# A change to a kernel

A Trainium2 kernel in raw Bass. Each change is traced through the code before it is run; then its result is given, and at the end why.

## The inputs

From the reference program:

~~~python
D_MODEL = 1024
BATCH = 1
SEQ = 1024
DEPTH = 1
CHUNK = 64
Q_BLOCK = 128
SB_HEAD_DIM = 64
SB_HEADS = (D_MODEL // 2) // SB_HEAD_DIM
SB_WIDTH = SB_HEADS * SB_HEAD_DIM
GLA_HEADS = 4
GLA_DV = (D_MODEL // 2) // GLA_HEADS
GLA_DK = GLA_DV // 2
GLA_VWIDTH = GLA_HEADS * GLA_DV
GLA_KWIDTH = GLA_HEADS * GLA_DK
GLA_GATE_RANK = 16
GLA_TAU = 16.0
MIX_WIDTH = SB_WIDTH + GLA_VWIDTH
D_FF = 2816
CONV_WIDTH = 3
N_MOD = 6
EPS = 1e-6
IN_SPLITS = (SB_WIDTH, SB_WIDTH, SB_WIDTH,
             GLA_KWIDTH, GLA_KWIDTH, GLA_VWIDTH,
             GLA_VWIDTH, GLA_GATE_RANK)
IN_WIDTH = sum(IN_SPLITS)
HEAD_DIM = 64
SWA_HEADS = 8
SWA_KV_HEADS = 2
SWA_WINDOW = 128
DSA_HEADS = 8
DSA_KV_RANK = 128
IDX_HEADS = 8
IDX_DIM = 64
IDX_TOPK_MAX = 256
DSA_QBLOCK = 128
REL_BUCKETS = 32
REL_MAX_DIST = 128
N_SELF_HEADS = SWA_HEADS + DSA_HEADS
MEM_LEN = 256
MEM_HEADS = 4
MEM_HEAD_DIM = D_MODEL // MEM_HEADS
D_FF_2 = 4 * D_MODEL
DN_ALPHA = (2.0 * DEPTH) ** 0.25
LN_EPS = 1e-5
def setup_inputs(seed=0):
    out = dict(first_inputs(seed))
    for name, value in second_inputs(seed + 1).items():
        if name != "x":
            out[name + "_2"] = value
    return out
def setup_inputs(seed=0):
    import zlib
    import numpy as np
    out = dict(_drawn_inputs(seed))
    spreads = {}
    factors = {'g_gla_out': 6.221,
     'g_norm2': 3.825,
     'b_conv': 7.446,
     'ln_emb_b_2': 4.741,
     'b_in_2': 8.0,
     'swa_sinks_2': 59.432,
     'dsa_kv_norm_g_2': 8.0,
     'idx_k_ln_g_2': 8.0,
     'idx_k_ln_b_2': 8.0,
     'b_o_2': 6.518,
     'ln1_b_2': 5.226,
     'xa_bq_2': 64.0,
     'xa_bkv_2': 8.0,
     'xa_bo_2': 6.676,
     'ln2_b_2': 5.478,
     'b_up_2': 8.0,
     'b_down_2': 8.0,
     'ln3_b_2': 5.589}
    for name, (base, spread) in spreads.items():
        noise = np.random.default_rng([zlib.crc32(name.encode()), seed]).standard_normal(out[name].shape)
        drawn = base * np.exp(spread * noise) if base else spread * noise
        out[name] = __import__('jax').numpy.asarray(drawn.astype(out[name].dtype))
    for name, factor in factors.items():
        out[name] = (out[name] * factor).astype(out[name].dtype)
    return out
~~~

## The kernel

This version passes the check below. Parts that the changes do not touch are left out, as marked.

~~~python
from contextlib import ExitStack
import numpy as np
import concourse.bass as bass
from concourse import mybir
from concourse.alu_op_type import AluOpType as ALU
F = mybir.dt.float32
R = mybir.dt.float32r
U32 = mybir.dt.uint32
I32 = mybir.dt.int32
BF = mybir.dt.bfloat16
ACT = mybir.ActivationFunctionType
AX = mybir.AxisListType.X
ds = bass.ds
P = 128
S = 1024
D = 1024
NT = S // P
KT = D // P
CW = 256
# ... lines 20 to 30 left out
SWA_HEADS, SWA_GROUP = 8, 4
DSA_HEADS, DC = 8, 128
TOPK = 256
BUCKETS, MAX_DIST = 32, 128
MEM, MEM_HEADS, MEM_HD = 256, 4, 256
BAND = 384
class Kernel:
    def __init__(self, nc, ctx, dram):
        self.nc, self.ctx, self.dram = nc, ctx, dram
        self.named, self.used_sems = {}, []
        self.psum = ctx.enter_context(nc.psum_tensor("psum", [P, 8 * 512], F))
# ... lines 42 to 47 stand in the diff
        names = ("w_loaded", "w_hi_done", "w_ready", "lin_mm", "lin_evac", "lin_stored")
        self.wsem = {n: [self.sem(f"{n}{s}") for s in range(2)] for n in names}
        self.wbase = {n: [0, 0] for n in names}
        self.next_slot = 0
        self.used_sems = []
    def sb(self, ctx, name, shape, dt=F):
        self.named[name] = self.named.get(name, 0) + 1
        if self.named[name] > 1:
            name = f"{name}_{self.named[name]}"
        return ctx.enter_context(self.nc.sbuf_tensor(name, shape, dt))
    def sem(self, name):
# ... lines 59 to 64 stand in the diff
        self.used_sems = []
    def is_dram(self, ap):
        return len(ap.shape) == 1
    def scratch(self, name, shape):
        return self.nc.dram_tensor(name, shape, F, kind="Internal").ap()
def rows(ap, n=P):
    return ap.rearrange("(a n) -> a n", a=1).broadcast_to([n, ap.shape[0]])
def looped(e, n, body, peel=1):
# ... lines 73 to 76 left out
    elif n > peel + 1:
        with e.Fori(peel, n) as i:
            body(i)
def setup(k):
    nc = k.nc
    made = k.sem("ident_made")
    with nc.Block() as block:
        @block.gpsimd
        def _(pool):
            pool.memset(k.ident[:, :], 0.0).then_inc(made, 1)
            pool.wait_ge(made, 1)
            pool.affine_select(out=k.ident[:, :], in_=k.ident[:, :], compare_op=ALU.not_equal,
                               fill=1.0, base=0, pattern=[[-1, P]], channel_multiplier=1).then_inc(made, 1)
            pool.wait_ge(made, 2)
# ... lines 91 to 99 left out
def modulation(k, mod):
    nc, d = k.nc, k.dram
    n = 6 * D // CW
    with ExitStack() as c:
# ... lines 104 to 108 left out
        ones = k.sb(c, "ada_ones", [P, P])
        c_in, b_in, silu, bc, ones_made = (k.sem("ada_" + x) for x in ("c_in", "b_in", "silu", "bcast", "ones"))
        loaded = [k.sem(f"ada_loaded{s}") for s in range(NS)]
        used = [k.sem(f"ada_used{s}") for s in range(NS)]
        evac = [k.sem(f"ada_evac{s}") for s in range(NS)]
        with nc.Block() as block:
# ... lines 115 to 124 left out
            def _(pool):
                pool.memset(ones[:, :], 1.0).then_inc(ones_made, 1)
# ... lines 127 to 131 left out
            def _(pe):
# ... lines 133 to 136 left out
                        pe.wait_ge(evac[s], i)
                        for t in range(KT):
                            mm = pe.matmul(k.bank[s][:, 0:CW], cb[:, t, :], w[s][:, t * CW:(t + 1) * CW],
                                           start=t == 0, stop=t == KT - 1)
                        mm.then_inc(used[s], 1)
# ... lines 142 to 147 stand in the diff
                    dve.tensor_scalar(cb[:, t, :], ones[:, :], csig[:, t:t + 1], None, ALU.mult).then_inc(bc, 1)
                dve.wait_ge(b_in, 16)
                def body(i):
                    for s in range(NS):
# ... lines 152 to 161 left out
def turn(k, name, src, hh, hl, n_tiles=NT, ahead=None):
    nc = k.nc
    NB = 4
    with ExitStack() as c:
        y = [k.sb(c, f"{name}_y{s}", [P, D]) for s in range(NB)]
        loaded = [k.sem(f"{name}_loaded{s}") for s in range(NB)]
        turned, hi, lo = (k.sem(f"{name}_{x}") for x in ("turned", "hi", "lo"))
        with nc.Block() as block:
            @block.sync
            def _(sp):
                for i in range(n_tiles):
                    if i >= NB:
                        sp.wait_ge(turned, 2 * (i - NB + 1))
                    sp.dma_start(y[i % NB][:, :], src[i * P:(i + 1) * P, :]).then_inc(loaded[i % NB], 16)
# ... lines 176 to 182 left out
            def _(pe):
                for n in range(2 * n_tiles):
                    i, half = n // 2, n % 2
                    pe.wait_ge(loaded[i % NB], 16 * (i // NB + 1))
                    if n >= 8:
                        pe.wait_ge(lo, n - 7)
                    for j in range(4):
                        t = half * 4 + j
                        mm = pe.transpose(k.bank[n % 8][:, j * P:(j + 1) * P], y[i % NB][:, t * P:(t + 1) * P],
# ... lines 192 to 194 left out
            def _(act):
                if ahead:
                    ahead.early(act, "hi", min(1, ahead.early_done["load"]))
                for n in range(2 * n_tiles):
                    i, half = n // 2, n % 2
                    act.wait_ge(turned, n + 1)
                    act.activation(hh[:, half * 4:half * 4 + 4, i * P:(i + 1) * P],
# ... lines 202 to 205 left out
            def _(dve):
                for n in range(2 * n_tiles):
                    i, half = n // 2, n % 2
                    dst = (slice(None), slice(half * 4, half * 4 + 4), slice(i * P, (i + 1) * P))
                    dve.wait_ge(hi, n + 1)
                    dve.tensor_tensor(hl[dst], k.bank[n % 8][:, :].rearrange("p (a b) -> p a b", a=4),
                                      hh[dst].bitcast(F), ALU.subtract).then_inc(lo, 1)
                dve.wait_ge(lo, 2 * n_tiles)
def norm(k, name, kind, gain, shift, hh=None, hl=None, out=None, ahead=None):
    nc = k.nc
    into_x = out is None and not (hh is not None and kind == "rms")
# ... lines 217 to 231 stand in the diff
        if k.is_dram(gain):
            g_rows = k.sb(c, f"{name}_g", [P, D])[:, :]
            n_rows += 1
        if shift is not None and k.is_dram(shift):
            s_rows = k.sb(c, f"{name}_s", [P, D])[:, :]
            n_rows += 1
        stored = [sem(f"stored{s}") for s in range(NB)] if out is not None else None
        turned, hi, lo = (sem(x) for x in ("turned", "hi", "lo")) if hh is not None else (None,) * 3
        target = lambda i: k.x[:, i, :] if into_x else y[i % NB][:, :]
        with nc.Block() as block:
            @block.sync
            def _(sp):
                if k.is_dram(gain):
                    sp.dma_start(g_rows, rows(gain)).then_inc(rows_in, 16)
                if shift is not None and k.is_dram(shift):
                    sp.dma_start(s_rows, rows(shift)).then_inc(rows_in, 16)
                if ahead:
                    ahead.early(sp, "load", 2)
                if out is not None:
                    for i in range(NT):
                        sp.wait_ge(ready, i + 1)
                        sp.dma_start(out[i * P:(i + 1) * P, :], y[i % NB][:, :]).then_inc(stored[i % NB], 16)
                    for s in range(NB):
                        sp.wait_ge(stored[s], 16 * (NT // NB))
            @block.gpsimd
            def _(pool):
                pool.memset(eps[:, :], EPS if kind == "rms" else LN_EPS).then_inc(eps_made, 1)
                if ahead:
                    ahead.early(pool, "lo", 1)
                if shift is not None:
                    pool.wait_ge(rows_in, 16 * n_rows)
                    for i in range(NT):
                        pool.wait_ge(scaled, i + 1)
                        pool.tensor_tensor(target(i), target(i), s_rows, ALU.add).then_inc(ready, 1)
                if ahead:
                    ahead.early(pool, "lo", 2)
            @block.scalar
            def _(act):
# ... lines 270 to 280 stand in the diff
                                       ACT.Copy).then_inc(hi, 1)
                if ahead:
                    ahead.early(act, "hi", 2)
# ... lines 284 to 297 stand in the diff
                dve.wait_ge(std_done, 1)
                dve.reciprocal(rstd[:, :], std[:, :]).then_inc(rstd_done, 1)
                dve.wait_ge(rstd_done, 1)
                dve.wait_ge(rows_in, 16 * n_rows)
                def scale(i):
                    if not into_x and i >= NB:
                        if hh is not None:
# ... lines 305 to 319 stand in the diff
                    dve.wait_ge(hi, n + 1)
                    dve.tensor_tensor(hl[dst], k.bank[n % 8][:, :].rearrange("p (a b) -> p a b", a=4),
                                      hh[dst].bitcast(F), ALU.subtract).then_inc(lo, 1)
                scale(0)
                for i in range(NT):
                    if i + 1 < NT:
                        scale(i + 1)
# ... lines 327 to 332 stand in the diff
                    dve.wait_ge(ready, NT)
            if hh is not None:
                @block.tensor
                def _(pe):
                    for n in range(2 * NT):
                        i, half = n // 2, n % 2
                        pe.wait_ge(ready, i + 1)
                        if n >= 8:
                            pe.wait_ge(lo, n - 7)
                        for j in range(4):
                            t = half * 4 + j
                            mm = pe.transpose(k.bank[n % 8][:, j * P:(j + 1) * P],
                                              target(i)[:, t * P:(t + 1) * P], k.ident[:, :])
                        mm.then_inc(turned, 1)
class Linear:
    def __init__(self, k, w, n, kind, hh=None, hl=None, width=CW, tokens=S, banks=None):
        self.k, self.w, self.n, self.kind, self.hh, self.hl = k, w, n, kind, hh, hl
        self.width, self.tokens = width, tokens
        self.banks = (2 * tokens // S if tokens == S else 0) * 2 if kind == "T" else tokens // (2 * P)
# ... lines 352 to 359 left out
        for s in range(2):
            uses = self.uses[s] = (n + 1 - (s ^ self.s0)) // 2
            for name, step in (("w_loaded", 16), ("w_hi_done", 1), ("w_ready", 1), ("lin_mm", self.banks),
                               ("lin_evac", self.banks)):
                k.wbase[name][s] += step * uses
    def at(self, name, s, count):
        return self.k.wsem[name][s], self.base[name][s] + count
# ... lines 367 to 379 left out
    def load(self, sp, c, i, s):
        if not self.own("load", c):
            return
        sp.wait_ge(*self.at("w_ready", s, i))
        sp.dma_start(self.k.w_raw[s][:, 0:KT * self.width], self.w[c, :, :]).then_inc(self.k.wsem["w_loaded"][s], 16)
    def hi(self, act, c, i, s):
        if not self.own("hi", c):
            return
        act.wait_ge(*self.at("w_loaded", s, 16 * i + 16))
        act.wait_ge(*self.at("lin_mm", s, self.banks * i))
# ... lines 390 to 392 left out
    def lo(self, pool, c, i, s):
        if not self.own("lo", c):
            return
        pool.wait_ge(*self.at("w_hi_done", s, i + 1))
# ... lines 397 to 406 left out
    def products(self, pe):
        k, W, T = self.k, self.width, self.tokens
        def step(c, i, s):
            pe.wait_ge(*self.at("w_ready", s, i + 1))
            pe.wait_ge(*self.at("lin_evac", s, self.banks * i))
            wh, wl = k.w_hi[s], k.w_lo[s]
            for b in range(self.banks):
                if self.kind == "T" and T == S:
                    f, half = b // 2, b % 2
# ... lines 416 to 434 left out
def project(k, name, lin, dst, bias=None, ahead=None):
    nc = k.nc
    n, kind, width = lin.n, lin.kind, lin.width
    with ExitStack() as c:
        stage = [k.sb(c, f"{name}_stage{s}", [P, 8 * width]) for s in range(2)]
        bias_in = k.sem(f"{name}_bias_in")
        stored = [k.sem(f"{name}_stored{s}") for s in range(2)]
        if bias is not None:
            bt = k.sb(c, f"{name}_bias", [P, 2 * n] if kind == "T" else [P, n * width])
        with nc.Block() as block:
# ... lines 445 to 491 left out
            def _(dve):
                if bias is not None:
                    dve.wait_ge(bias_in, 16)
                def step(c, i, s):
                    reached(dve, stored[s], 16 * i)
                    for b in range(4):
                        dve.wait_ge(*lin.at("lin_mm", s, 4 * i + b + 1))
                        if kind == "T":
                            dst_, src = stage[s][:, 512 * b:512 * b + 512], lin.out(s, b)[:, :]
# ... lines 501 to 504 left out
                            e.then_inc(k.wsem["lin_evac"][s], 1)
                        elif bias is None:
                            dve.tensor_copy(stage[s][:, 2 * b * width:2 * (b + 1) * width],
                                            lin.out(s, b)[:, 0:2 * width]).then_inc(k.wsem["lin_evac"][s], 1)
                        else:
# ... lines 510 to 513 left out
                            e.then_inc(k.wsem["lin_evac"][s], 1)
                lin.chunks(dve, step)
def scaled_residual(k, dve, brow, done):
    for i in range(NT):
        dve.scalar_tensor_tensor(out=k.x[:, i, :], in0=k.x[:, i, :], scalar=ALPHA, in1=brow,
                                 op0=ALU.mult, op1=ALU.add).then_inc(done, 1)
    dve.wait_ge(done, NT)
def project_residual(k, name, lin, gate=None, bias=None, ahead=None):
    nc, n = k.nc, lin.n
    with ExitStack() as c:
        scaled, bias_in, gated = (k.sem(f"{name}_{x}") for x in ("scaled", "bias_in", "gated"))
        brow = k.sb(c, f"{name}_bias", [P, D]) if bias is not None else None
        tmp = k.sb(c, f"{name}_gated", [P, 2, CW])
        with nc.Block() as block:
            @block.sync
            def _(sp):
                if bias is not None:
                    sp.dma_start(brow[:, :], rows(bias)).then_inc(bias_in, 16)
# ... lines 532 to 548 left out
            def _(dve):
                if bias is not None:
                    dve.wait_ge(bias_in, 16)
                    scaled_residual(k, dve, brow[:, :], scaled)
                def step(c, i, s):
                    for b in range(4):
                        dve.wait_ge(*lin.at("lin_mm", s, 4 * i + b + 1))
                        for j in range(2):
                            src = lin.out(s, b)[:, j * CW:(j + 1) * CW]
                            xt = k.x[:, 2 * b + j, ds(c * CW, CW)]
                            if gate is not None:
                                m = dve.tensor_tensor(tmp[:, j, :], src, gate[:, ds(c * CW, CW)], ALU.mult)
                                m.then_inc(gated, 1)
                                dve.wait_ge(gated, c * 8 + (2 * b + j + 1))
# ... lines 563 to 568 stand in the diff
class Slots:
    def __init__(self, k, uses, w_up, w_down):
        self.k, self.uses, self.first = k, uses, (w_up[0, :, :], w_down[0, :, :])
        self.early_done = {"load": 0, "hi": 0, "lo": 0}
        self.base = {name: list(v) for name, v in k.wbase.items()}
# ... lines 574 to 577 left out
    def at(self, name, s, count):
        return self.k.wsem[name][s], self.base[name][s] + count
# ... lines 580 to 586 left out
    def own(self, what, s, use):
        return not isinstance(use, int) or use > 0 or s >= self.early_done[what]
    def load(self, sp, s, use, src):
        if self.own("load", s, use):
            sp.wait_ge(*self.at("w_ready", s, use))
            sp.dma_start(self.k.w_raw[s][:, :], src).then_inc(self.k.wsem["w_loaded"][s], 16)
    def split_hi(self, act, s, use):
        if self.own("hi", s, use):
            act.wait_ge(*self.at("w_loaded", s, 16 * use + 16))
            if isinstance(use, int) and use == 0:
                act.wait_ge(*self.at("lin_mm", s, 0))
            act.activation(self.k.w_hi[s][:, :], self.k.w_raw[s][:, :], ACT.Copy)\
               .then_inc(self.k.wsem["w_hi_done"][s], 1)
    def split_lo(self, pool, s, use):
        if self.own("lo", s, use):
            pool.wait_ge(*self.at("w_hi_done", s, use + 1))
            pool.tensor_tensor(self.k.w_lo[s][:, :], self.k.w_raw[s][:, :], self.k.w_hi[s][:, :].bitcast(F),
                               ALU.subtract).then_inc(self.k.wsem["w_ready"][s], 1)
def up_products(k, pe, hh, hl, mm):
    for f in range(2):
        for half in range(2):
# ... lines 608 to 615 left out
def down_products(k, pe, a_hi, a_lo, out, mm, waits):
    tile, half = out // 2, out % 2
# ... lines 618 to 624 left out
def ffn_conv(k, wt, w_up, w_down, conv, hh, hl, gate):
    nc = k.nc
    G = NF1 // 2
    PAD = 2
    with ExitStack() as c:
        sem = lambda n: k.sem("ffn1_" + n)
# ... lines 631 to 636 left out
        conv_in, padded, up_mm, up_out, conved, silued, prod, mult, a_hi_done, a_lo_done, dn_mm, dn_out, gated = (
            sem(n) for n in ("conv_in", "padded", "up_mm", "up_out", "conved", "silued", "prod", "mult",
                             "a_hi", "a_lo", "dn_mm", "dn_out", "gated"))
        with nc.Block() as block:
# ... lines 641 to 653 left out
            def _(pe):
                def up(n):
                    pe.wait_ge(*wt.at("w_ready", 0, n + 1))
                    pe.wait_ge(up_out, 4 * n)
                    up_products(k, pe, hh, hl, up_mm)
                def down(g, outs):
                    pe.wait_ge(*wt.at("w_ready", 1, g + 1))
                    pe.wait_ge(a_lo_done, 2 * g + 2)
                    for o in outs:
                        free = 16 * g + o - 3
                        down_products(k, pe, a_hi, a_lo, o, dn_mm,
                                      (lambda: pe.wait_ge(dn_out, free)) if not isinstance(g, int) or free > 0
# ... lines 666 to 681 left out
            def _(act):
# ... lines 683 to 703 left out
                def a_part(n, s):
                    act.wait_ge(mult, n + 1)
# ... lines 706 to 738 left out
            def _(pool):
                for s in range(2):
                    pool.memset(raw[s][:, :, 0:PAD], 0.0).then_inc(padded, 1)
                def a_part(n, s):
                    pool.wait_ge(a_hi_done, n + 1)
                    pool.tensor_tensor(a_lo[:, s, :], u[s][:, 0, :], a_hi[:, s, :].bitcast(F),
                                       ALU.subtract).then_inc(a_lo_done, 1)
# ... lines 746 to 753 left out
                looped(pool, G - 1, lambda g: group(g, True))
                group(G - 1, False)
            @block.vector
            def _(dve):
                dve.wait_ge(conv_in, 16)
                dve.wait_ge(padded, 2)
                def conv_steps(n, s, first):
# ... lines 761 to 763 left out
                    for v in range(2):
                        co = lambda j: cw[:, n, v, j:j + 1] if isinstance(n, int) else cw[:, ds(n, 1), v, j]
                        dve.tensor_scalar(u[s][:, v, :], raw[s][:, v, 2:2 + S], co(2), co(3),
                                          ALU.mult, ALU.add).then_inc(prod, 1)
                    for j in (1, 0):
                        for v in range(2):
                            co = cw[:, n, v, j:j + 1] if isinstance(n, int) else cw[:, ds(n, 1), v, j]
                            dve.wait_ge(prod, n * 4 + (1 - j) * 2 + v + 1)
                            dve.scalar_tensor_tensor(out=u[s][:, v, :], in0=raw[s][:, v, j:j + S], scalar=co,
                                                     in1=u[s][:, v, :], op0=ALU.mult, op1=ALU.add)\
                               .then_inc(prod if j else conved, 1)
                    dve.wait_ge(silued, n + 1)
                    dve.tensor_tensor(u[s][:, 0, :], u[s][:, 0, :], u[s][:, 1, :], ALU.mult).then_inc(mult, 1)
                def add_down(g, outs):
                    for o in outs:
                        tile, half = o // 2, o % 2
                        cols = slice(half * 512, half * 512 + 512)
                        dve.wait_ge(dn_mm, 16 * g + o + 1)
                        dve.tensor_tensor(tmp[:, o % 2, :], k.bank[4 + o % 4][:, :], gate[:, cols], ALU.mult)\
                           .then_inc(gated, 1)
# ... lines 784 to 789 stand in the diff
                    g = j + 1
                    add_down(g - 1, range(8))
                    conv_steps(2 * g, 0, False)
                    add_down(g - 1, range(8, 16))
                    conv_steps(2 * g + 1, 1, False)
# ... lines 795 to 800 stand in the diff
    with ExitStack() as c:
        sem = lambda n: k.sem("ffn2_" + n)
        r = k.sb(c, "ffn2_relu", [P, 2, S])
        a_hi = k.sb(c, "ffn2_a_hi", [P, 2, S], R)
        a_lo = k.sb(c, "ffn2_a_lo", [P, 2, S], R)
        bu = k.sb(c, "ffn2_b_up", [P, 2 * G])
        brow = k.sb(c, "ffn2_b_down", [P, D])
        bias_in, scaled, up_mm, up_out, squared, a_hi_done, a_lo_done, dn_mm, dn_out = (
            sem(n) for n in ("bias_in", "scaled", "up_mm", "up_out", "squared", "a_hi", "a_lo", "dn_mm", "dn_out"))
        with nc.Block() as block:
            @block.sync
            def _(sp):
# ... lines 813 to 817 left out
                looped(sp, G, body)
            @block.tensor
            def _(pe):
                def up(g):
                    pe.wait_ge(*wt.at("w_ready", 0, g + 1))
                    pe.wait_ge(up_out, 4 * g)
                    up_products(k, pe, hh, hl, up_mm)
                def down(g):
                    pe.wait_ge(*wt.at("w_ready", 1, g + 1))
                    pe.wait_ge(a_lo_done, g + 1)
                    for o in range(16):
                        free = 16 * g + o - 3
                        down_products(k, pe, a_hi, a_lo, o, dn_mm,
                                      (lambda: pe.wait_ge(dn_out, free)) if not isinstance(g, int) or free > 0
# ... lines 832 to 841 left out
            def _(act):
# ... lines 843 to 853 left out
                looped(act, G - 1, lambda g: group(g, True))
                group(G - 1, False)
            @block.gpsimd
            def _(pool):
                def group(g, more):
# ... lines 859 to 862 left out
                    pool.tensor_tensor(a_lo[:, :, :], r[:, :, :], a_hi[:, :, :].bitcast(F),
                                       ALU.subtract).then_inc(a_lo_done, 1)
                wt.split_lo(pool, 0, 0)
                looped(pool, G - 1, lambda g: group(g, True))
                group(G - 1, False)
            @block.vector
            def _(dve):
                dve.wait_ge(bias_in, 32)
                scaled_residual(k, dve, brow[:, :], scaled)
                def square(g):
# ... lines 873 to 877 left out
                    dve.wait_ge(up_out, 4 * g + 4)
                    dve.tensor_tensor(r[:, :, :], r[:, :, :], r[:, :, :], ALU.mult).then_inc(squared, 1)
                def add_down(g):
                    for o in range(16):
# ... lines 882 to 887 stand in the diff
                    add_down(j)
# ... lines 889 to 894 stand in the diff
        for lag, stage in stages:
            if m >= lag:
                stage(m - lag, m - lag, 0)
    def body(b):
# ... lines 899 to 907 left out
def reached(e, sem, value):
    if not isinstance(value, int) or value > 0:
        e.wait_ge(sem, value)
def stick_breaking(k, qkT, v, mix, lin, lin_dst):
    nc = k.nc
    with ExitStack() as c:
        sem = lambda n: k.sem("sb_" + n)
# ... lines 915 to 928 left out
        made = sem("keep_made")
        loaded = [sem(f"loaded{s}") for s in range(2)]
        scaled_q = [sem(f"scaled_q{s}") for s in range(2)]
        stored = [sem(f"stored{s}") for s in range(2)]
# ... lines 933 to 941 left out
        with nc.Block() as block:
            @block.sync
            def _(sp):
# ... lines 945 to 955 left out
                def store_lin(j, half):
                    sl, use = (half // 2) ^ lin.s0, NT * j + 4 * (half % 2) + 4
                    sp.wait_ge(*lin.at("lin_evac", sl, use))
                    sp.dma_start(lin_dst[(half % 2) * 512:(half % 2) * 512 + 512, ds((2 * j + half // 2) * LW, LW)]
                                 .rearrange("(i p) n -> p i n", p=P), stage[half % 2][:, :, :])\
                      .then_inc(lin_stored[half % 2], 16)
# ... lines 962 to 985 left out
            def _(pool):
                pool.memset(keep[:, :], 1.0).then_inc(made, 1)
                pool.memset(limit[:, :], 0.0).then_inc(made, 1)
                pool.memset(eighth[:, :], HD ** -0.5).then_inc(made, 1)
                pool.wait_ge(made, 3)
# ... lines 991 to 1089 left out
            def _(dve):
# ... lines 1091 to 1113 left out
                def stage_lin(n, pos, j):
                    tile, sl, half = pos % NT, slot(pos), pos % NT // 4
# ... lines 1116 to 1121 left out
                                      ALU.add).then_inc(k.wsem["lin_evac"][sl], 1)
                pipelined(dve, bodies, per, [(LATE, stage_lin), (0, suffix), (3, output)])
def gla(k, gqT, pn, gf, w_fg, b_fg, g_out, mix, ahead=None):
# ... lines 1125 to 1127 left out
    with ExitStack() as c:
        sem = lambda n: k.sem("gla_" + n)
# ... lines 1130 to 1155 left out
        stored = [sem(f"stored{s}") for s in range(2)]
# ... lines 1157 to 1159 left out
        with nc.Block() as block:
# ... lines 1161 to 1239 left out
            def _(act):
                act.preload_act_table_set("natural_log_exp_and_others")
                for i in range(NT):
# ... lines 1243 to 1249 left out
                    act.activation(ex[s][:, :], ex[s][:, :], ACT.Ln, bias=1.0).then_inc(ln_done, 1)
# ... lines 1251 to 1270 left out
            def _(dve):
                dve.wait_ge(made, 9)
# ... lines 1273 to 1276 left out
                for i in range(NT):
# ... lines 1278 to 1280 left out
                    dve.scalar_tensor_tensor(out=la[s][:, :], in0=PRE[:, 0:KW], scalar=0.0, in1=ex[s][:, :],
                                             op0=ALU.min, op1=ALU.subtract).then_inc(la_done, 1)
                    dve.wait_ge(dec_done, i + 1)
                    dve.tensor_tensor(kd[:, i, :], kd[:, i, :], dec[s][:, :], ALU.mult).then_inc(kd_done, 1)
                dve.wait_ge(decay_done, 1)
                for n in range(2 * NC):
# ... lines 1287 to 1289 left out
                    for r in range(2):
# ... lines 1291 to 1294 left out
                        else:
                            dve.scalar_tensor_tensor(out=state[rows_, pair, ch, :],
                                                     in0=state[rows_, pair, ch - 1, :],
                                                     scalar=decay[rows_, pair, ch:ch + 1], in1=new,
                                                     op0=ALU.mult, op1=ALU.add).then_inc(stated, 1)
                for i in range(NT):
                    r4 = rs[:, 4 * i:4 * i + 4]
                    dve.wait_ge(std, i + 1)
                    dve.reciprocal(r4, r4).then_inc(rstd, 1)
                    dve.wait_ge(rstd, i + 1)
                    dve.tensor_scalar(r4, r4, DK ** -0.5, None, ALU.mult).then_inc(scaled, 1)
                    dve.wait_ge(scaled, i + 1)
                    dve.wait_ge(gated, i + 1)
                    reached(dve, stored[i % 2], 16 * (i // 2))
                    for h in range(GLA_HEADS):
                        cols = slice(h * DV, (h + 1) * DV)
                        dve.scalar_tensor_tensor(out=o[i % 2][:, cols], in0=head_out(i, h),
                                                 scalar=rs[:, 4 * i + h:4 * i + h + 1], in1=gg[:, i, cols],
                                                 op0=ALU.mult, op1=ALU.mult).then_inc(o_done, 1)
def distance_buckets(window):
    exact = BUCKETS // 2
    hot = np.zeros((BUCKETS + 1, BAND), np.float32)
    for y in range(BAND):
        dist = 2 * P - 1 - y
        if dist < 0 or (window is not None and dist >= window):
            b = BUCKETS
        elif dist < exact:
            b = dist
        else:
            b = min(BUCKETS - 1, exact + int(np.log(dist / exact) / np.log(MAX_DIST / exact) * (BUCKETS - exact)))
        hot[b, y] = 1.0
    return hot
def bias_bands(k, scratch):
    nc, d = k.nc, k.dram
    H = SWA_HEADS + DSA_HEADS
    with ExitStack() as c:
# ... lines 1331 to 1372 stand in the diff
def window_attention(k, qT, kT, va, bands, sinks, mix):
    nc = k.nc
    with ExitStack() as c:
        sem = lambda n: k.sem("swa_" + n)
# ... lines 1377 to 1380 left out
        sink = k.sb(c, "swa_sink", [P, SWA_HEADS])
        p = [k.sb(c, f"swa_p{s}", [P, 2 * P]) for s in range(2)]
        pT_ = [k.sb(c, f"swa_pT{s}", [P, 2, P]) for s in range(2)]
        st = {n: k.sb(c, "swa_" + n, [P, 2 * NT]) for n in ("max", "shift", "sinkd", "esink", "den", "rden")}
        o = [k.sb(c, f"swa_o{s}", [P, NT, HD]) for s in range(2)]
        const_in = sem("const_in")
        loaded = [sem(f"loaded{s}") for s in range(2)]
        stored = [sem(f"stored{s}") for s in range(2)]
        z_done, logit, maxed, shifted, p_done, e_done, added, rden, turned, pT_done, pv, out = (
            sem(n) for n in ("z", "logit", "max", "shift", "p", "esink", "added", "rden", "turned", "pT", "pv", "out"))
        bodies, per = SWA_GROUP, 2 * NT
        col = lambda name, pos: st[name][:, pos:pos + 1]
# ... lines 1393 to 1485 left out
                    dve.tensor_scalar(col("shift", pos), snk, col("max", pos), -1.0, ALU.max, ALU.mult)\
# ... lines 1487 to 1503 left out
def sparse_prepare(k, cbT, ik_dram, iw_dram, cn, cT, ikT, iw):
    nc, d = k.nc, k.dram
    HI = DSA_HEADS
    with ExitStack() as c:
        sem = lambda n: k.sem("prep_" + n)
# ... lines 1509 to 1517 left out
        st = k.sb(c, "prep_st", [P, NT, 6])
        mv = k.sb(c, "prep_mv", [P, NT, 2])
        loaded, made, turned, sq, stats, aggr, std, rstd, scaled, cn_done, ik_steps, cT_mm, ikT_mm, copied = (
            sem(n) for n in ("loaded", "eps_made", "turned", "sq", "stats", "aggr", "std", "rstd", "scaled",
                             "cn", "ik_steps", "cT_mm", "ikT_mm", "copied"))
# ... lines 1523 to 1597 left out
        sem = lambda n: k.sem("idx_" + n)
        q = [k.sb(c, f"idx_q{s}", [HD, S]) for s in range(2)]
        r = [k.sb(c, f"idx_r{s}", [P, S]) for s in range(2)]
        loaded = [sem(f"loaded{s}") for s in range(2)]
# ... lines 1602 to 1662 left out
def select_top(k, score, jobs, mem, b_v, hh, hl):
# ... lines 1664 to 1669 left out
    with ExitStack() as c:
        sem = lambda x: k.sem("top_" + x)
# ... lines 1672 to 1688 left out
        stored = [sem(f"stored{j}") for j in range(2)]
# ... lines 1690 to 1694 left out
        for lin in (lin_k, lin_v):
# ... lines 1696 to 1699 left out
        with nc.Block() as block:
            @block.sync
            def _(sp):
# ... lines 1703 to 1711 left out
                for m, piece in enumerate(pieces):
# ... lines 1713 to 1723 left out
                    dst, src = jobs[(lin_q, lin_k, lin_v).index(lin)][1], stage[m % 2]
# ... lines 1725 to 1744 left out
            def _(act):
# ... lines 1746 to 1751 left out
                for m, piece in enumerate(pieces):
# ... lines 1753 to 1759 left out
                               .then_inc(k.wsem["lin_evac"][sl], 1)
                    else:
                        act.wait_ge(*lin.at("lin_mm", sl, i + 1))
                        for g in range(2):
                            cols = slice(g * CW, (g + 1) * CW)
                            a = act.activation(stage[m % 2][:, cols], lin.out(sl, 0)[:, cols], ACT.Identity,
                                               bias=bk[:, 2 * ch + g:2 * ch + g + 1] if lin is lin_k else 0.0)
                        a.then_inc(k.wsem["lin_evac"][sl], 1)
# ... lines 1768 to 1777 left out
            def _(pool):
# ... lines 1779 to 1793 left out
                for j in range(2):
                    half = slice(j * KT // 2, (j + 1) * KT // 2)
# ... lines 1796 to 1876 left out
def sparse_attention(k, qbT, w_uk, w_uv, cn, cT, mask, bands, rel_last, mix, ahead=None):
    nc = k.nc
    with ExitStack() as c:
        sem = lambda n: k.sem("dsa_" + n)
# ... lines 1881 to 1889 left out
        st = {n: k.sb(c, "dsa_" + n, [P, 2 * NT]) for n in ("shift", "den", "rden")}
        o = [k.sb(c, f"dsa_o{s}", [P, NT, HD]) for s in range(2)]
        far_in = sem("far_in")
        loaded = [sem(f"loaded{s}") for s in range(2)]
        stored = [sem(f"stored{s}") for s in range(2)]
# ... lines 1895 to 2015 left out
                    dve.tensor_reduce(col("shift", pos), w[:, 0:L], AX, ALU.max, negate=True).then_inc(shifted, 1)
# ... lines 2017 to 2034 left out
def memory_attention(k, qT, kT_dram, v_dram, mix, ahead=None):
    nc = k.nc
    KF = MEM_HD // P
    with ExitStack() as c:
        sem = lambda n: k.sem("xa_" + n)
# ... lines 2040 to 2044 left out
        st = {n: k.sb(c, "xa_" + n, [P, 4 * NT]) for n in ("max", "shift", "den", "rden")}
        o = [k.sb(c, f"xa_o{s}", [P, NT, MEM_HD]) for s in range(2)]
        kv_in = sem("kv_in")
        loaded = [sem(f"loaded{s}") for s in range(2)]
        stored = [sem(f"stored{s}") for s in range(2)]
# ... lines 2050 to 2118 left out
                    dve.tensor_scalar(col("shift", n), col("max", n), -(MEM_HD ** -0.5), None, ALU.mult)\
# ... lines 2120 to 2130 left out
def build(nc, d, out):
    with ExitStack() as ctx:
# ... lines 2133 to 2140 left out
        mv = k.scratch("mv", [MEM, D])
# ... lines 2142 to 2232 left out
def gain_rows(k, pairs, gate_row, gate, saved):
    with ExitStack() as c:
        g = [k.sb(c, "gain_row", [P, D]) for _ in pairs]
        loaded, done, stored = k.sem("gain_in"), k.sem("gain_done"), k.sem("rows_stored")
# ... lines 2237 to 2253 left out
    loaded = k.sem("rows_loaded")
# ... lines 2255 to 2311 left out
~~~

## The check

Each version is built for the chip and then run in the instruction-level simulator with its race detector on. The run must end, and the outputs must be finite and agree with the reference within bounds. A version can fail by a data race, a semaphore race, a deadlock, NaN or inf, wrong values, a read of memory that it has not written, or a refusal by the build. The simulator fills memory that was never written with NaN and refuses most reads of bytes that still belong to an earlier tile.

## Change 1, to the kernel above

~~~diff
--- before.py
+++ after.py
@@ -42,6 +42,7 @@
         self.bank = [self.psum[:, 512 * b:512 * b + 512] for b in range(8)]
         self.x = self.sb(ctx, "residual", [P, NT, D])
         self.ident = self.sb(ctx, "ident", [P, P])
+        self.stats = self.sb(ctx, "x_stats", [P, NT, 12])
         self.w_raw = [self.sb(ctx, f"w_raw{s}", [P, KT * CW]) for s in range(2)]
         self.w_hl = [self.sb(ctx, f"w_hl{s}", [P, 2, KT * CW], R) for s in range(2)]
         self.w_hi, self.w_lo = ([w[:, part, :] for w in self.w_hl] for part in range(2))
@@ -59,6 +60,11 @@
         handle = self.nc.alloc_semaphore(name=name)
         self.used_sems.append(handle)
         return handle
+    def x_stats(self, dve, tile, done=None):
+        for j in range(2):
+            e = dve.bn_stats(self.stats[:, tile, 6 * j:6 * j + 6], self.x[:, tile, 512 * j:512 * j + 512])
+        if done is not None:
+            e.then_inc(done, 1)
     def free_sems(self):
         self.nc.clear_and_free_semaphores(self.used_sems)
         self.nc.all_engine_barrier()
@@ -142,6 +148,8 @@
                 looped(pe, n // NS, body)
             @block.vector
             def _(dve):
+                for i in range(NT):
+                    k.x_stats(dve, i)
                 dve.wait_ge(silu, 1)
                 dve.wait_ge(ones_made, 1)
                 for t in range(KT):
@@ -217,15 +225,15 @@
     with ExitStack() as c:
         NB = 2
         y = [k.sb(c, f"{name}_y{s}", [P, D]) for s in range(NB)]
-        st = k.sb(c, f"{name}_stats", [P, NT, 12])
         mv = k.sb(c, f"{name}_mv", [P, NT, 2])
         std = k.sb(c, f"{name}_std", [P, NT])
+        minus_mean = k.sb(c, f"{name}_minus_mean", [P, NT])
         rstd = k.sb(c, f"{name}_rstd", [P, NT])
         eps = k.sb(c, f"{name}_eps", [P, 1])
         sem = lambda x: k.sem(f"{name}_{x}")
-        rows_in, eps_made, stats_raw, aggr, stats, std_done, rstd_done, scaled, ready = (
-            sem(x) for x in ("rows_in", "eps_made", "stats_raw", "aggr", "stats", "std_done", "rstd_done",
-                             "scaled", "ready"))
+        rows_in, eps_made, aggr, stats, std_done, rstd_done, centred, scaled, ready = (
+            sem(x) for x in ("rows_in", "eps_made", "aggr", "stats", "std_done", "rstd_done",
+                             "centred", "scaled", "ready"))
         g_rows = gain
         s_rows = shift
         n_rows = 0
@@ -270,11 +278,23 @@
                 if ahead:
                     ahead.early(act, "hi", 1)
                 act.wait_ge(eps_made, 1)
-                act.wait_ge(stats, NT if kind == "ln" else 1)
+                act.wait_ge(stats, 1)
                 act.activation(std[:, :], mv[:, :, 1], ACT.Sqrt, bias=eps[:, 0:1]).then_inc(std_done, 1)
-                if hh is not None:
+                def centre(i):
+                    if kind == "ln" and i < NT:
+                        if out is not None:
+                            reached(act, stored[i % NB], 16 * (i // NB))
+                        act.activation(target(i), k.x[:, i, :], ACT.Identity, bias=minus_mean[:, i:i + 1])\
+                           .then_inc(centred, 1)
+                centre(0)
+                if hh is None:
+                    for i in range(1, NT):
+                        centre(i)
+                else:
                     for n in range(2 * NT):
                         i, half = n // 2, n % 2
+                        if half == 0:
+                            centre(i + 1)
                         act.wait_ge(turned, n + 1)
                         act.activation(hh[:, half * 4:half * 4 + 4, i * P:(i + 1) * P],
                                        k.bank[n % 8][:, :].rearrange("p (a b) -> p a b", a=4),
@@ -284,14 +304,12 @@
             @block.vector
             def _(dve):
                 for i in range(NT):
-                    for j in range(2):
-                        dve.bn_stats(st[:, i, 6 * j:6 * j + 6], k.x[:, i, 512 * j:512 * j + 512]).then_inc(stats_raw, 1)
-                for i in range(NT):
-                    dve.wait_ge(stats_raw, 2 * (i + 1))
-                    a = dve.bn_aggr(mv[:, i, :], st[:, i, :])
-                    a.then_inc(stats if kind == "ln" else aggr, 1)
+                    a = dve.bn_aggr(mv[:, i, :], k.stats[:, i, :])
+                    a.then_inc(aggr, 1)
+                dve.wait_ge(aggr, NT)
+                if kind == "ln":
+                    dve.tensor_scalar(minus_mean[:, :], mv[:, :, 0], -1.0, None, ALU.mult).then_inc(stats, 1)
                 if kind == "rms":
-                    dve.wait_ge(aggr, NT)
                     dve.tensor_tensor(std[:, :], mv[:, :, 0], mv[:, :, 0], ALU.mult).then_inc(aggr, 1)
                     dve.wait_ge(aggr, NT + 1)
                     dve.tensor_tensor(mv[:, :, 1], mv[:, :, 1], std[:, :], ALU.add).then_inc(stats, 1)
@@ -305,15 +323,13 @@
                             dve.wait_ge(turned, 2 * (i - NB + 1))
                         else:
                             dve.wait_ge(stored[i % NB], 16 * (i // NB))
-                    done = scaled if shift is not None else ready
-                    if kind == "rms":
-                        dve.scalar_tensor_tensor(out=target(i), in0=k.x[:, i, :], scalar=rstd[:, i:i + 1],
-                                                 in1=g_rows, op0=ALU.mult, op1=ALU.mult).then_inc(done, 1)
-                    else:
-                        dve.tensor_scalar(target(i), k.x[:, i, :], mv[:, i, 0:1], rstd[:, i:i + 1],
-                                          ALU.subtract, ALU.mult).then_inc(rstd_done, 1)
-                        dve.wait_ge(rstd_done, i + 2)
-                        dve.tensor_tensor(target(i), target(i), g_rows, ALU.mult).then_inc(done, 1)
+                    src = k.x[:, i, :]
+                    if kind == "ln":
+                        dve.wait_ge(centred, i + 1)
+                        src = target(i)
+                    dve.scalar_tensor_tensor(out=target(i), in0=src, scalar=rstd[:, i:i + 1], in1=g_rows,
+                                             op0=ALU.mult, op1=ALU.mult)\
+                       .then_inc(scaled if shift is not None else ready, 1)
                 def lows(n):
                     i, half = n // 2, n % 2
                     dst = (slice(None), slice(half * 4, half * 4 + 4), slice(i * P, (i + 1) * P))
@@ -327,6 +343,9 @@
                     if hh is not None:
                         lows(2 * i)
                         lows(2 * i + 1)
+                    elif out is None:
+                        dve.wait_ge(ready, i + 1)
+                        k.x_stats(dve, i)
                 if hh is not None:
                     dve.wait_ge(lo, 2 * NT)
                 if out is None:
@@ -563,6 +582,10 @@
                                 src = tmp[:, j, :]
                             e = dve.tensor_tensor(xt, xt, src, ALU.add)
                         e.then_inc(k.wsem["lin_evac"][s], 1)
+                        if isinstance(c, int) and c == n - 1:
+                            dve.wait_ge(*lin.at("lin_evac", s, 4 * i + b + 1))
+                            for tile in (2 * b, 2 * b + 1):
+                                k.x_stats(dve, tile)
                 lin.chunks(dve, step)
                 for s in range(2):
                     dve.wait_ge(*lin.at("lin_evac", s, 4 * (n // 2)))
@@ -784,6 +807,8 @@
                         dve.wait_ge(gated, 16 * g + o + 1)
                         dve.tensor_tensor(k.x[:, tile, cols], k.x[:, tile, cols], tmp[:, o % 2, :], ALU.add)\
                            .then_inc(dn_out, 1)
+                        if isinstance(g, int) and g == G - 1 and o % 2 and o > 1:
+                            k.x_stats(dve, tile - 1)
                 conv_steps(0, 0, True)
                 conv_steps(1, 1, True)
                 def body(j):
@@ -795,6 +820,7 @@
                 looped(dve, G - 1, body)
                 add_down(G - 1, range(16))
                 dve.wait_ge(dn_out, 16 * G)
+                k.x_stats(dve, NT - 1)
 def ffn_squared_relu(k, wt, w_up, w_down, b_up, b_down, hh, hl):
     nc = k.nc
     G = F2C
@@ -882,6 +908,8 @@
                         xt = k.x[:, o // 2, (o % 2) * 512:(o % 2) * 512 + 512]
                         dve.wait_ge(dn_mm, 16 * g + o + 1)
                         dve.tensor_tensor(xt, xt, k.bank[4 + o % 4][:, :], ALU.add).then_inc(dn_out, 1)
+                        if isinstance(g, int) and g == G - 1 and o % 2 and o > 1:
+                            k.x_stats(dve, o // 2 - 1)
                 square(0)
                 def body(j):
                     square(j + 1)
@@ -889,6 +917,7 @@
                 looped(dve, G - 1, body)
                 add_down(G - 1)
                 dve.wait_ge(dn_out, 16 * G)
+                k.x_stats(dve, NT - 1)
 def pipelined(e, bodies, per, stages):
     deepest = max(lag for lag, _ in stages)
     for m in range(per):
@@ -1331,42 +1360,33 @@
         sem = lambda n: k.sem("bias_" + n)
         rel = k.sb(c, "bias_rel", [BUCKETS + 1, H])
         hot = k.sb(c, "bias_hot", [BUCKETS + 1, 2, BAND])
-        wide = k.sb(c, "bias_wide", [BUCKETS + 1, H, P])
-        ones = k.sb(c, "bias_ones", [BUCKETS + 1, P])
-        row = [k.sb(c, f"bias_row{s}", [P, BAND]) for s in range(2)]
-        made, loaded, widened, mm, out = (sem(n) for n in ("made", "loaded", "widened", "mm", "out"))
-        stored = [sem(f"stored{s}") for s in range(2)]
+        row = k.sb(c, "bias_row", [SWA_HEADS, 2, BAND])
+        made, loaded, mm, out, stored = (sem(n) for n in ("made", "loaded", "mm", "out", "stored"))
         with nc.Block() as block:
             @block.gpsimd
             def _(pool):
                 pool.memset(rel[:, :], NEG).then_inc(made, 1)
-                pool.memset(ones[:, :], 1.0).then_inc(made, 1)
             @block.sync
             def _(sp):
-                sp.wait_ge(made, 2)
+                sp.dma_start(hot[:, :, :], d["buckets"].rearrange("a b y -> b a y")).then_inc(loaded, 16)
+                sp.wait_ge(made, 1)
                 sp.dma_start(rel[0:BUCKETS, :], d["rel_bias"]).then_inc(loaded, 16)
-                sp.dma_start(hot[:, :, :], d["buckets"].rearrange("a b y -> b a y")).then_inc(loaded, 16)
-                for g in range(H):
-                    sp.wait_ge(out, g + 1)
-                    sp.dma_start(scratch[g, :, :], row[g % 2][:, :]).then_inc(stored[g % 2], 16)
-                for s in range(2):
-                    sp.wait_ge(stored[s], 16 * H // 2)
+                for a in range(2):
+                    sp.wait_ge(out, a + 1)
+                    sp.dma_start(scratch[a * SWA_HEADS:(a + 1) * SWA_HEADS, :, :],
+                                 row[:, a:a + 1, :].broadcast_to([SWA_HEADS, P, BAND])).then_inc(stored, 16)
+                sp.wait_ge(stored, 32)
             @block.tensor
             def _(pe):
-                for g in range(H):
-                    pe.wait_ge(widened, g + 1)
-                    reached(pe, out, g - 1)
-                    pe.matmul(k.bank[g % 2][:, 0:BAND], wide[:, g, :], hot[:, g // SWA_HEADS, :],
-                              start=True, stop=True).then_inc(mm, 1)
+                pe.wait_ge(loaded, 32)
+                for a in range(2):
+                    pe.matmul(k.bank[a][0:SWA_HEADS, 0:BAND], rel[:, a * SWA_HEADS:(a + 1) * SWA_HEADS],
+                              hot[:, a, :], start=True, stop=True).then_inc(mm, 1)
             @block.vector
             def _(dve):
-                dve.wait_ge(loaded, 32)
-                for g in range(H):
-                    dve.tensor_scalar(wide[:, g, :], ones[:, :], rel[:, g:g + 1], None, ALU.mult).then_inc(widened, 1)
-                for g in range(H):
-                    dve.wait_ge(mm, g + 1)
-                    reached(dve, stored[g % 2], 16 * (g // 2))
-                    dve.tensor_copy(row[g % 2][:, :], k.bank[g % 2][:, 0:BAND]).then_inc(out, 1)
+                for a in range(2):
+                    dve.wait_ge(mm, a + 1)
+                    dve.tensor_copy(row[:, a, :], k.bank[a][0:SWA_HEADS, 0:BAND]).then_inc(out, 1)
 def band_of(scratch, g):
     flat = scratch[g, :, :].rearrange("p y -> (p y)")
     return flat[P - 1:P - 1 + P * (BAND - 1)].rearrange("(p y) -> p y", y=BAND - 1)[:, 0:2 * P]
~~~

### Trace

1. Hunks in order.
- `Kernel`: new persistent `self.stats` `[P, NT, 12]`, and new `x_stats(dve, tile, done=None)`, which issues two `bn_stats` over `k.x`.
- `modulation`: eight `k.x_stats` calls at the start of the vector stream.
- `norm` setup: `st` and `stats_raw` go; `minus_mean` `[P, NT]` and `centred` come.
- `norm` scalar: waits `stats >= 1`; `centre(i)` writes `target(i)` for "ln".
- `norm` vector: `bn_aggr` reads `k.stats`; `minus_mean` is made; one `scalar_tensor_tensor` serves both kinds; `x_stats(i)` runs when `hh` and `out` are both None.
- `project_residual`: stats of tiles 2b and 2b+1 on the last chunk.
- `ffn_conv`, `ffn_squared_relu`: stats of the previous tile in the last group, and of tile 7 at the end.
- `bias_bands`: two matmuls into banks 0 and 1, partitions 0..7; `row` `[8, 2, 384]`; two broadcasting stores.

2. `self.stats` takes 8*12*4 = 384 bytes per partition, now for the whole kernel. In `norm` 384 bytes leave and 32 arrive. Elsewhere growth is 384 bytes and the totals cannot be formed from the printed lines. The names `self.stats` (tensor) and `x_stats` (method) do not clash, and `norm`'s local semaphore `stats` is separate from `k.stats`.

3. Modulation. Does `k.x` hold the input at this point? Lines 91 to 99 and the order in `build` are left out, so the load is not printed. The reads write only `k.stats`, and no printed line of this block writes `k.x`. The following `dve.wait_ge(silu, 1)` is unchanged. No claim can be made against the unseen load.

4. Norm aggregation. Eight `bn_aggr` give `aggr` = 8; `dve.wait_ge(aggr, NT)` asks for 8. For "ln", `tensor_scalar(minus_mean, mv[:, :, 0], -1.0, ...)` then raises `stats` to 1. For "rms", `aggr` goes to 9, the wait is for NT + 1 = 9, and the final add raises `stats` to 1. ACT waits for 1 in both cases, so its read of all `mv[:, :, 1]` follows all eight aggregates. The old NT count belonged to per-tile increments that are gone.

5. Who writes `k.stats` before `bn_aggr`? The two `bn_stats` are issued in an earlier block with no increment. The Trainium skill's Vector page warns that a DVE read straight after the write it depends on can be stale without a semaphore, and that one intervening DVE op removes this. Tile 7's stats come last; `bn_aggr` of tile 7 comes after seven other aggregates. Tile 0's stats are followed by those of later tiles. In `project_residual`, b = 3 issues tiles 6 and 7 last, and aggregates 0..5 precede aggregate 6. So no stats read directly follows its write, and a block boundary lies between too. How the detector treats that boundary is not printed; this stays the main exposure.

6. Centring, into `k.x`. `centre(0)`: x[0] - mean, `centred` = 1. DVE `scale(0)` waits `centred >= 1`, then reads and writes `target(0)`. With `hh`, ACT at n = 0 issues `centre(1)` before `turned >= 1`; DVE `scale(1)` waits 2, then `lows(0)`. At n = 6, i = 3, ACT issues `centre(4)`; DVE has `scale(4)` before `lows(6)`. At n = 14, `centre(8)` is stopped by `i < NT`. No cycle: each centre precedes the `turned` wait, and DVE needs only tile i+1 before the lows of tile i.

7. Centring, with `out`. `y` has two slots. `centre(0)` and `centre(1)` skip the wait. `centre(2)` waits `stored[0] >= 16`, the store of tile 0, which needs `ready` 1, hence `scale(0)`, hence `centred` 1: already issued. `centre(7)` waits `stored[1] >= 48`, stores of tiles 1, 3, 5. Could ACT overwrite `y[0]` while the pool still adds its shift? The store follows `ready`, which follows that add, so the `stored` wait covers it. For rms with `hh`, `centre` does nothing and the `turned` wait in `scale` stands.

8. Arithmetic. (x - mean) * rstd * g equals the old subtract, multiply, multiply. `bias=minus_mean[:, i:i + 1]` is a per-partition pointer in fp32, ordered by `stats`. `rstd_done` now counts only the reciprocal, and its wait is for 1.

9. Stats inside `norm`. `dve.wait_ge(ready, i + 1)` precedes `x_stats(i)`; with a shift, pool raises `ready` from `scaled`, already raised by `scale(i)`. At i = 7 the wait is 8. `k.stats` is overwritten only after `aggr >= 8`. When "ln" centres in place, only tile i's centre, scale and shift write tile i, and all are chained to `ready`.

10. `project_residual`. With n = D // CW = 4, the last chunk is c = 3. Is it a Python int? `looped` enters `Fori` only for `n > peel + 1`; two slots per trip give two trips, fitting the unrolled case, though `chunks` is left out. For i = 1, b = 0, slot s: the wait is base + 5, which `e.then_inc` has just raised. The j = 0 add has no increment but sits ahead of `e` on the strict FIFO Vector queue, and the wait on `e` stands between it and the reads. Columns of chunks 0..2 are many ops older.

11. FFN stats. `add_down(G - 1, range(16))` has int g; loop bodies reach at most G-2. At o = 3 tile 0 is read, whose adds were o = 0 and 1; at o = 15 tile 6, adds 12 and 13. Is a same-engine dependence open? In `ffn_conv`, `wait_ge(gated, 16g+o+1)` waits on a multiply issued after add o-1, so adds o-3 and o-2 precede it on the queue. In `ffn_squared_relu` no such wait exists: `dn_mm` for o proves, through `free = 16g+o-3`, only adds up to o-4. Two full adds, o-1 and o, lie between add o-2 and the read, which is more than the one intervening op the skill measured as enough. Tile 7 is read after `wait_ge(dn_out, 16 * G)`. Each tile 0..7 is covered once.

12. `bias_bands`. Pool's memset gives `made` = 1; SP waits 1 before the `rel` DMA; `hot` is independent. `pe.wait_ge(loaded, 32)` needs both DMAs in full, since 32 is their total. Stationary `rel[:, 8a:8a+8]` is [33, 8], moving `hot[:, a, :]` is [33, 384], output [8, 384]: 1536 bytes, inside a bank. Row 32 keeps NEG as before. DVE waits `mm` a+1 and writes `row[:, a, :]`, a different half each time, so the removed WAR waits have nothing to guard. SP waits `out` a+1 and stores [8, 128, 384] with a zero step on the source, which a source may have. The partition dim stays dim 0. 8*128 = 1024 runs is far below 65,535. `stored >= 32` covers both. Each of the 128 scratch rows gets the same row as the widened matmul gave.

13. Weighing. Every count traced closes and the arithmetic is unchanged. The riskiest access is the unsemaphored reuse on the Vector engine: `x_stats(dve, o // 2 - 1)` in `ffn_squared_relu`, and `k.stats` across blocks. The two adds between o-2 and the read, and `wait_ge(dn_out, 16 * G)` for tile 7, close it. Should it fail, a data race reported there is the likeliest form. The forecast is a pass.

Verdict before the run: it passes the check (chance of passing: 77 in 100).

### Result

The version failed with a data race.

~~~text
RaceCondition: Single-core race (core 0)
READ(residual) without proper synchronization with prior op WRITE(residual) which is DVE instruction #3593, but this READ is only synchronized with DVE instructions through #3592.
Prior Instruction I-19835 : DVE TensorTensor wait:S[ffn2_dn_mm]>=241 out=[dt.float32@residual_set:[[8192, 128], [1, 512]]] in=[dt.float32@residual_set:[[8192, 128], [1, 512]], dt.float32@psum_set+2048:[[4096, 128], [1, 512]]] op=AluOpType.add  update:S[ffn2_dn_out]++1
Current Instruction I-19842 : DVE BNStats out=[dt.float32@x_stats_set:[[96, 128], [1, 6]]] in=[dt.float32@residual_set:[[8192, 128], [1, 512]]] 
~~~

## Trying a fix

Step 11 named this exposed read but excused it by two intervening adds. Instruction I-19835 is add o=0 of g=15 (dn_mm>=241); I-19842 reads tile 0 at o=3, ordered only through #3592. A dn_out wait for add o-2, 16g+o-1, belongs before x_stats; ffn_conv already waits on gated and needs no edit.

~~~diff
--- before.py
+++ after.py
@@ -910,4 +910,5 @@
                         dve.tensor_tensor(xt, xt, k.bank[4 + o % 4][:, :], ALU.add).then_inc(dn_out, 1)
                         if isinstance(g, int) and g == G - 1 and o % 2 and o > 1:
+                            dve.wait_ge(dn_out, 16 * g + o - 1)
                             k.x_stats(dve, o // 2 - 1)
                 square(0)
~~~

At o=3 the wait asks for 242, so both adds of tile 0 have completed before its statistics; later odd o follow the same count. Adds o-1 and o may raise dn_out during the wait, but their increments come after the counted ones on one queue, as with the PE wait. All counted adds are already issued, so no deadlock arises. The main remaining risk is a second fault in the final norm, hidden so far. Chance of passing: 90 in 100.

The patched version passed the check.

The pass confirms that the wait orders the early-tile reads in `ffn_squared_relu` for the race detector, and no fault in the final norm came to light; the patched version was not run on a chip. The patch cures the fault. It keeps the one-tile lag and waits for exactly the adds needed. No other printed place needs mending.

## Why change 1 failed

The rule comes from the check's message: a read needs a wait or an explicit drain that proves the earlier write complete, on the same engine too. Before the change, add o of a group touched what add o of the group before had written, and the `dn_mm` wait covered that through `free`; `dn_out` at 16 * G covered later blocks.

On a chip (not run) harm is unlikely. The Trainium skill's Vector page measured stale same-engine reads only between consecutive ops and found that one intervening DVE op removed them; here at least two adds intervene. Those measurements used other ops, and the page says AWS's compiler also wants a semaphore.

The trace in hindsight. Step 11 reached the exact place and number: `dn_mm` "proves, through `free = 16g+o-3`, only adds up to o-4", while the read at o needs o-3 and o-2. It then closed on "more than the one intervening op the skill measured as enough". That assumed the race detector accepts distance on the Vector queue.

The code argued against it before the run. `dve.wait_ge(dn_out, 16 * G)` stands before the tile 7 stats, and `project_residual` gained a `lin_evac` wait on its own engine's add just before `x_stats`. In `ffn_conv` the `gated` wait covers the adds, as step 11 found. Of the new residual reads behind Vector adds, only the early-tile one in `ffn_squared_relu` had no wait that covers its adds.

Step 10 leaned partly on columns being "many ops older", which is likewise no ordering; the wait on the later `e` is what covers them. Step 5 used the same distance argument for the `k.stats` reads; that no read directly follows its write is true but orders nothing for this detector. Step 13 repeated step 11's closure, though it named this access as riskiest and a data race as the likely form. Apart from the failure, step 2's growth of 384 bytes elsewhere does not hold for `bias_bands`, which gives up `wide` (8192 bytes per partition) and `ones` (512) while its `row` storage stays at 3072. The patched version leaves the `ffn_conv`, `project_residual` and cross-block `k.stats` accesses unchanged, so the check accepts those.

To carry over. When a read is added behind same-engine writes, compute the highest write count that some wait proves complete and compare it with the last write needed. Instructions lying in between may suffice on the chip but do not satisfy this race detector.
